# A change to a kernel

A Trainium2 kernel in raw Bass. Each change is traced through the code before it is run; then its result is given, and at the end why.

## The inputs

From the reference program:

~~~python
D_MODEL = 1024
BATCH = 1
SEQ = 1024
DEPTH = 1
M_WIDTH = D_MODEL // 2
M_HEADS = 4
M_HEAD_DIM = M_WIDTH // M_HEADS
M_CHUNK = 64
M_CONV = 4
N_WIDTH = D_MODEL - M_WIDTH
N_HEADS = 8
N_KV_GROUPS = 2
N_HEAD_DIM = N_WIDTH // N_HEADS
KV_WIDTH = N_KV_GROUPS * N_HEAD_DIM
CMP_BLOCK = 32
CMP_STRIDE = 16
CMP_HIDDEN = 2 * N_HEAD_DIM
SLC_BLOCK = 64
SLC_TOPK = 16
WINDOW = 512
NSA_Q_BLOCK = 32
ROPE_THETA = 10000.0
MOE_GROUPS = 4
EXPERTS_PER_GROUP = 8
N_EXPERTS = MOE_GROUPS * EXPERTS_PER_GROUP
TOP_K_IN_GROUP = 2
EXPERT_FF = D_MODEL // 2
MOE_ROW_BLOCK = 128
RMS_EPS = 1e-6
IN_WIDTHS = (M_WIDTH, M_WIDTH, M_WIDTH, M_WIDTH, M_HEADS, M_HEADS, N_WIDTH, KV_WIDTH, KV_WIDTH, KV_WIDTH, KV_WIDTH, KV_WIDTH, KV_WIDTH, 3 * N_HEADS)
IN_WIDTH = sum(IN_WIDTHS)
kernel_name = 'hybrid_mlstm_nsa_hmoe_block'
~~~

The reference program's inputs, by name, type and shape:

~~~text
x: float32 [1, 1024, 1024]
c: float32 [1, 1024]
positions: int32 [1, 1024]
ada_w: float32 [1, 1024, 6144]
ada_b: float32 [1, 6144]
norm_mix_pre: float32 [1, 1024]
norm_mix_post: float32 [1, 1024]
norm_ffn_pre: float32 [1, 1024]
norm_ffn_post: float32 [1, 1024]
w_in: float32 [1, 1024, 3360]
mlstm_conv_w: float32 [1, 4, 1024]
mlstm_gate_b: float32 [1, 8]
mlstm_head_norm: float32 [1, 512]
cmp_pe_k: float32 [1, 32, 64]
cmp_w1_k: float32 [1, 2048, 128]
cmp_w2_k: float32 [1, 128, 64]
cmp_pe_v: float32 [1, 32, 64]
cmp_w1_v: float32 [1, 2048, 128]
cmp_w2_v: float32 [1, 128, 64]
w_out: float32 [1, 1024, 1024]
router_grp_w: float32 [1, 1024, 4]
router_grp_b: float32 [1, 4]
router_exp_w: float32 [1, 1024, 32]
router_exp_b: float32 [1, 32]
expert_w1: float32 [1, 32, 1024, 512]
expert_w3: float32 [1, 32, 1024, 512]
expert_w2: float32 [1, 32, 512, 1024]
~~~

## The kernel

This version passes the check below. Parts that the changes do not touch are left out, as marked.

~~~python
from contextlib import ExitStack
import numpy as np
import concourse.bass as bass
from concourse import mybir
F32 = mybir.dt.float32
I32 = mybir.dt.int32
BF16 = mybir.dt.bfloat16
ALU = mybir.AluOpType
ACT = mybir.ActivationFunctionType
AX = mybir.AxisListType
P = 128
S = D = 1024
NT = S // P
KT = D // P
CH = S // 512
HD = 64
NH = 8
MH = 4
MW = 512
NEG = -1e30
EPS = 1e-6
NCMP = 63
NE = 32
NOV = 15
FF = 512
# ... lines 26 to 29 left out
MKT = 12294
# ... lines 31 to 33 left out
QT = RING0 + 8192
KSL, KWN, KCT = QT + 4096, QT + 5120, QT + 6144
VV = QT + 8224
MQT = VV + 2048
YM = MQT + 4096
# ... lines 39 to 41 left out
MH_SCALE = float(np.float32(P ** -0.5))
# ... lines 43 to 67 left out
        before = [("xT2", t - 1, 0), ("xT2", t - 1, 1)] if t else []
# ... lines 69 to 95 left out
def build(nc, d, out):
    JOB = job_list()
    ITEMS = ring_items(d)
    with ExitStack() as ctx:
        def sem(name):
            return ctx.enter_context(nc.semaphore(name))
        arena = ctx.enter_context(nc.sbuf_tensor("arena", [P, WORDS], F32))
        ps = ctx.enter_context(nc.psum_tensor("ps", [P, 8, 512], F32))
        def view(at, *shape, parts=P):
            n = int(np.prod(shape))
            v = arena[0:parts, at:at + n]
            if len(shape) == 2:
                v = v.rearrange("p (a b) -> p a b", b=shape[1])
            if len(shape) == 3:
                v = v.rearrange("p (a b c) -> p a b c", b=shape[1], c=shape[2])
            return v
        small = [SMALL]
        def tiny(*shape, parts=P, dt=F32):
            at = small[0]
            small[0] += int(np.prod(shape))
            assert small[0] <= WORDS
            v = view(at, *shape, parts=parts)
            return v if dt is F32 else v.bitcast(dt)
# ... lines 119 to 124 left out
        qT = view(QT, 4, S)
        kslT, kwnT = view(KSL, S), view(KWN, S)
        pairs_kv = [view(KCT + 1040 * a, 1040) for a in range(2)]
        vv = view(VV, NT, 4 * HD)
        yn, ym = view(MQT, NT, MW), view(YM, NT, MW)
# ... lines 130 to 145 left out
        wts, kw = [temp(MH, P) for _ in range(2)], [temp(MH, P) for _ in range(2)]
        num, inter = [temp(MH, P + 1) for _ in range(2)], [temp(MH, P + 1) for _ in range(2)]
        state = [temp(MH, P + 1) for _ in range(2)]
        junk_h = temp(MH, P)
# ... lines 150 to 157 stand in the diff
        mod = tiny(48)
        scale1, shift1, scale2, shift2 = (tiny(KT) for _ in range(4))
        sc_col = tiny(KT)
        ones = tiny(1)
        ada_sum = [view(at_, 4, 512) for at_ in (CONV, YM + 2048, CONV)]
        sum_sq, rstd = tiny(NT), tiny(NT)
        gate_b = tiny(8)
# ... lines 165 to 181 stand in the diff
        hop5 = tiny(8, 2, parts=4)
        gm32 = tiny(1, parts=32)
        vec = view(V1 + 2048, P, parts=124)
        hid = temp(2, 2, 64)
        pos_i, pos_f, ang, turns = view(MKT, S).bitcast(I32), view(MKT + S, S), view(MKT + 2 * S, S), view(MKT + 3 * S, S)
# ... lines 187 to 208 left out
        hbias_ready = sem("hbias_ready")
        decay_in, decay_masked, decay_exp = sem("decay_in"), sem("decay_masked"), sem("decay_exp")
# ... lines 211 to 222 stand in the diff
        xt = [view(E0 + D * i, D) for i in range(2)]
        yT = [view(E0 + D * (2 + i), KT, P) for i in range(2)]
# ... lines 225 to 255 left out
        hots, before, prefix, rank = route(NT, NE), route(NT, NE), route(NT, NE), route(NT, NE)
# ... lines 257 to 262 left out
        w13 = [[view(W + 4096 * n, KT, FF) for n in range(2)] for W in (W0, W1)]
        w2s = [view(W + 8192, 4, D) for W in (W0, W1)]
# ... lines 265 to 275 left out
        y2 = [view(W0 + D * (NG + i), D) for i in range(NG)]
        junk_g = view(W0 + 2 * NG * D, D)
# ... lines 278 to 285 stand in the diff
        x_sq, x_ms, x_sqrt, xn2_done = sem("x_sq"), sem("x_ms"), sem("x_sqrt"), sem("xn2_done")
        xn_stored = [sem(f"xn_stored{i}") for i in range(2)]
        exp_args, exps_done, hots_ready, slots_hot = sem("exp_args"), sem("exps_done"), sem("hots_ready"), sem("slots_hot")
        w13_in = [[sem(f"w{2 * n + 1}_in{i}") for n in range(2)] for i in range(2)]
        w2_in = [sem(f"w2_in{i}") for i in range(2)]
# ... lines 291 to 299 left out
        idx_seen, store_seen = sem("idx_seen"), sem("store_seen")
# ... lines 301 to 360 stand in the diff
            j = JOB[name]
            if j >= 8:
                eng.wait_ge(bank_read[j % 8], j // 8)
            return bank(name)
        def ready(eng, name):
            eng.wait_ge(psum_ready, JOB[name] + 1)
            return bank(name)
        def read(ins, name):
            ins.then_inc(bank_read[JOB[name] % 8], 1)
        def was_read(eng, name):
            eng.wait_ge(bank_read[JOB[name] % 8], JOB[name] // 8 + 1)
# ... lines 372 to 375 left out
        def end_stage(eng, k):
            eng.drain().then_inc(stage_end[k], 1)
            eng.wait_ge(stage_end[k], 4)
        def chain(eng, step):
            count = [0]
            def link(ins):
                count[0] += 1
                ins.then_inc(step, 1)
                eng.wait_ge(step, count[0])
# ... lines 385 to 390 left out
        def _(sp):
            rows = [(0, "ada_b"), (48, "norm_mix_pre"), (56, "norm_mix_post"), (64, "norm_ffn_pre"),
                    (72, "norm_ffn_post"), (80, "c"), (88, "mlstm_head_norm")]
            for at_row, name in rows:
                src = d[name].rearrange("(r p) -> r p", p=P)
                sp.dma_start(vec[at_row:at_row + src.shape[0], :], src).then_inc(vec_in, 16)
            sp.dma_start(vec[92:124, :], d["mlstm_conv_w"].rearrange("j (r p) -> (j r) p", p=P)).then_inc(vec_in, 16)
            def load_ring(i):
# ... lines 399 to 402 left out
                for col, part, src in ITEMS[i]:
# ... lines 404 to 406 left out
                    with nc.allow_non_contiguous_dma(reason="gate weights are 8 and 24 columns"):
                        sp.dma_start(dst[:, :, col:col + src.shape[2]], src).then_inc(ring_in[i % 3], 16)
# ... lines 409 to 412 left out
            with nc.allow_non_contiguous_dma(reason="small gate weights and columns, once"):
                for a, n in enumerate("kv"):
                    src = d["cmp_pe_" + n].rearrange("(j o) d -> o d j", o=2)
                    for o in range(2):
                        sp.dma_start(pairs_kv[a][o * HD:(o + 1) * HD, S:S + 16], src[o]).then_inc(const_in, 16)
            sp.dma_start(w2c[:, 0, :], d["cmp_w2_k"]).then_inc(const_in, 16)
            sp.dma_start(w2c[:, 1, :], d["cmp_w2_v"]).then_inc(const_in, 16)
            sp.dma_start(gate_b, d["mlstm_gate_b"].broadcast_to([P, 8])).then_inc(const_in, 16)
            sp.dma_start(freq, d["rope_cols"]).then_inc(const_in, 16)
            sp.dma_start(pos_i, d["positions"].broadcast_to([P, S])).then_inc(const_in, 16)
# ... lines 423 to 425 left out
            sp.dma_start(bc, d_nmx.rearrange("r l -> (r l)").rearrange("(a n) -> a n", a=1).broadcast_to([P, 32 * P])
                         .rearrange("p (h c l) -> p h c l", h=MH, c=NT)).then_inc(decay_in, 16)
            sp.dma_start(a_old, d_old.rearrange("r a -> a r").broadcast_to([P, 32])).then_inc(decay_in, 16)
# ... lines 429 to 437 stand in the diff
            sp.dma_start(b_router[:, 0:4], d["router_grp_b"].broadcast_to([P, 4])).then_inc(router_in, 16)
            sp.dma_start(b_router[:, 4:36], d["router_exp_b"].broadcast_to([P, NE])).then_inc(router_in, 16)
            sp.wait_ge(pool_e, 1)
            for b in range(NE, NB):
                sp.dma_start(d_y[b * P:(b + 1) * P, :].rearrange("p (a n) -> p a n", a=4),
                             zero_row.unsqueeze(1).broadcast_to([P, 4, 256])).then_inc(y_zeroed, 16)
# ... lines 444 to 449 stand in the diff
                    sp.dma_start(xt[t % 2], d["x"][(t + 2) * P:(t + 3) * P, :]).then_inc(xt_in[t % 2], 16)
                sp.wait_ge(xn2_done, t + 1)
                sp.dma_start(d_xn[t * P:(t + 1) * P, :], xn2[t % 2]).then_inc(xn_stored[t % 2], 16)
            sp.dma_start(w13[1][0], d["expert_w1"][1].rearrange("(k p) n -> p k n", p=P)).then_inc(w13_in[1][0], 16)
# ... lines 454 to 456 left out
            sp.dma_start(w13[1][1], d["expert_w3"][1].rearrange("(k p) n -> p k n", p=P)).then_inc(w13_in[1][1], 16)
            sp.wait_ge(stage_end["E"], 4)
            sp.wait_ge(xg_in[0], 16)
            sp.dma_start(w2s[1], d["expert_w2"][1].rearrange("(k p) n -> p k n", p=P)).then_inc(w2_in[1], 16)
            def load_weights(i, s):
                e = sp.value_load(block_tab[0:1, bass.ds(2 * i + s, 1)], min_val=0, max_val=NE - 1)
                sp.wait_ge(up_part[s], 2 * i + 1)
                for n, name in enumerate(("expert_w1", "expert_w3")):
                    sp.dma_start(w13[s][n], d[name][bass.ds(e, 1)].rearrange("a (k p) n -> p (a k) n", p=P))\
                      .then_inc(w13_in[s][n], 16)
                sp.wait_ge(down_done[s], i + 1)
                sp.dma_start(w2s[s], d["expert_w2"][bass.ds(e, 1)].rearrange("a (k p) n -> p (a k) n", p=P))\
                  .then_inc(w2_in[s], 16)
# ... lines 470 to 481 left out
        def _(pool):
            link = chain(pool, pool_step)
            link(nc.gpsimd.memset(ident, 0.0))
# ... lines 485 to 496 stand in the diff
            pool.wait_ge(psum_ready, JOB["ada03"] + 1)
            nc.gpsimd.memset(conv_raw[:, :, 0:3], 0.0).then_inc(pool_const, 1)
            pool.wait_ge(hop_out, 1)
            with nc.allow_non_contiguous_dma(reason="64 values each"):
# ... lines 501 to 515 left out
            pool.wait_ge(decay_in, 32)
# ... lines 517 to 522 stand in the diff
            link(nc.gpsimd.affine_select(out=upper, in_=ones_sq, compare_op=ALU.is_gt, fill=0.0, base=0,
                                         pattern=[[1, P]], channel_multiplier=-1))
            for v_, n_, b_ in ((iota32, NE, 0), (iota8, 8, 0), (iota4, 4, 0), (iota8m, 8, -64), (iota4m, 4, -64),
                               (iota15, NOV, 0), (iota48, NB, 0), (iota128, P, 0)):
                nc.gpsimd.iota(v_, [[1, n_]], base=b_, channel_multiplier=0, allow_small_or_imprecise_dtypes=True)
# ... lines 528 to 560 left out
        def _(act):
# ... lines 562 to 564 left out
            for c in range(CH):
                for t in range(4 * c, 4 * c + 4):
# ... lines 567 to 569 left out
                    nc.scalar.activation(junk[:, t % 2, :], xn[:, t, :], ACT.Square,
                                         accum_out=sum_sq[:, t:t + 1]).then_inc(sq_done, 1)
# ... lines 572 to 646 left out
            for t in range(NT):
                b = ready(act, ("mv", t))
                read(nc.scalar.activation(v1[:, t, :, 0:P], b.rearrange("p (h n) -> p h n", h=MH), ACT.Copy,
                                          scale=MH_SCALE), ("mv", t))
            act.wait_ge(hop_in, 96)
            for t in range(NT):
                b = ready(act, ("mo", t))
                read(nc.scalar.activation(ym[:, t, :], b, ACT.Sigmoid), ("mo", t))
            end_stage(act, "B")
            for a in range(2):
                act.wait_ge(hbias_ready, a + 1)
                b = ready(act, ("chid", a))
# ... lines 659 to 665 stand in the diff
                    last = nc.scalar.activation(bc[:, h, c, :], bc[:, h, c, :], ACT.Exp,
                                                bias=gcols[:, 0, 8 * h + c:8 * h + c + 1])
                last.then_inc(decay_exp, 1)
            def weigh_keys(c):
# ... lines 670 to 672 left out
                for h in range(MH):
                    r = 8 * h + c
                    last = nc.scalar.activation(kw[c % 2][:, h, :], b[:, P * h:P * h + P], ACT.Copy,
                                                scale=gcols[:, 3, r:r + 1])
                read(last, ("kr", c))
            weigh_keys(0)
            for c in range(NT):
                if c + 2 < NT:
                    weigh_keys(c + 1)
                for p in range(2):
# ... lines 683 to 685 left out
                    for h in range(2):
                        r = 8 * (2 * p + h) + c
                        last = nc.scalar.activation(inter[c % 2][:, 2 * p + h, :], b[:, 129 * h:129 * h + 129], ACT.Copy,
                                                    scale=gcols[:, 1, r:r + 1])
# ... lines 690 to 693 left out
                for h in range(MH):
                    last = nc.scalar.activation(junk_h[:, h, :], num[c % 2][:, h, 0:P], ACT.Square,
                                                scale=inv_den[:, c % 2, h:h + 1], accum_out=ssq4[:, c % 2, h:h + 1])
                last.then_inc(h_sq, 1)
                act.wait_ge(h_sq, c + 1)
                nc.scalar.activation(rs4[:, c % 2, :], ssq4[:, c % 2, :], ACT.Sqrt, scale=1.0 / P,
                                     bias=eps_col).then_inc(h_sqrt, 1)
# ... lines 701 to 730 stand in the diff
                if t >= 2:
                    act.wait_ge(psum_ready, JOB[("out", t - 2, 1)] + 1)
                read(nc.scalar.copy(yT[t % 2][:, 0:4, :], b.rearrange("p (k n) -> p k n", n=P)), ("yT", t, 0))
            def e_router(t):
# ... lines 735 to 737 left out
                for k in range(4):
                    last = nc.scalar.activation(h2T[:, k, :], b[:, P * k:P * k + P], ACT.Identity,
                                                scale=scale2[:, k:k + 1], bias=mod[:, 24 + k:25 + k])
                read(last, ("xT2", t, 0))
            e_turned(0)
            for t in range(NT):
# ... lines 744 to 756 left out
                nc.scalar.activation(junk_e, y_row, ACT.Square, accum_out=ys).then_inc(y_sq, 1)
# ... lines 758 to 761 left out
                nc.scalar.activation(junk_e, x2[:, t, :], ACT.Square, accum_out=xs_).then_inc(x_sq, 1)
# ... lines 763 to 766 left out
            nc.scalar.activation(dg, dg, ACT.Exp).then_inc(exps_done, 1)
            nc.scalar.activation(e2, e2, ACT.Exp).then_inc(exps_done, 1)
# ... lines 769 to 771 left out
            def silu_and_store(i, s):
                act.wait_ge(up_part[s], 2 * i + 2)
                nc.scalar.activation(act1[s], ps[:, 2, :], ACT.Silu).then_inc(silu_part[s], 1)
# ... lines 775 to 803 left out
        def _(pe):
# ... lines 805 to 903 left out
            for g in range(2):
                last = nc.tensor.matmul(b[HD * g:HD * g + HD, 0:NCMP], w2c[:, 0, :], hid[:, 0, g, 0:NCMP],
                                        start=True, stop=True)
            last_of(last)
# ... lines 908 to 914 stand in the diff
                at_c = slice(P * c, P * c + P)
                b = claim(pe, ("S", c))
# ... lines 917 to 932 left out
            for c in range(NT):
# ... lines 934 to 942 left out
                else:
# ... lines 944 to 1023 stand in the diff
                dgr = diag[i].rearrange("p k n -> p (k n)")
# ... lines 1025 to 1128 left out
        def _(dve):
# ... lines 1130 to 1257 left out
            for i, n in enumerate(("mq", "mk")):
                dst = (mqT, mkT)[i]
                for j in range(4):
# ... lines 1261 to 1265 left out
                    for s in range(1, 4):
                        ins = V.scalar_tensor_tensor(dst[:, j, :], conv_raw[:, m % 2, s:s + S], tap(s), dst[:, j, :],
# ... lines 1268 to 1270 left out
                    ins.then_inc(conv_done, 1)
# ... lines 1272 to 1283 left out
            link(V.tensor_tensor(gm_col[:, 1, :], mod[:, 40:48], cols[:, 72:80], ALU.mult))
            for a in range(2):
# ... lines 1286 to 1292 stand in the diff
                if c >= 2:
                    dve.wait_ge(psum_ready, JOB[("num", c - 2, 1)] + 1)
                read(V.tensor_tensor(wts[c % 2], b.rearrange("p (h n) -> p h n", h=MH), bc[:, :, c, :], ALU.mult),
                     ("S", c))
# ... lines 1297 to 1339 left out
            normalise(NT - 1)
# ... lines 1341 to 1385 stand in the diff
                ins = V.tensor_tensor(diag[i], bc_id, gm_col[:, i, :].unsqueeze(2).broadcast_to([P, KT, P]), ALU.mult)
            ins.then_inc(diag_ready, 1)
            for i, dst in enumerate((gm_row, gf_row)):
# ... lines 1389 to 1579 left out
~~~

## The check

Each version is built for the chip and then run in the instruction-level simulator with its race detector on. The run must end, and the outputs must be finite and agree with the reference within bounds. A version can fail by a data race, a semaphore race, a deadlock, NaN or inf, wrong values, a read of memory that it has not written, or a refusal by the build. The simulator fills memory that was never written with NaN and refuses most reads of bytes that still belong to an earlier tile.

## Change 1, to the kernel above

~~~diff
--- before.py
+++ after.py
@@ -150,8 +150,6 @@
         ident = tiny(P)
         ident_b = tiny(P // 2).bitcast(BF16)
         masks_at = small[0]
-        causal = tiny(P // 2).bitcast(BF16)
-        behind = tiny(P // 2).bitcast(BF16)
         cmask = tiny(NT * HD // 2).bitcast(BF16).rearrange("p (t n) -> p t n", n=HD)
         masks_end = small[0]
         cols = tiny(124)
@@ -165,17 +163,18 @@
         sgate = tiny(NT, 24)
         gcols = tiny(4, 32)
         a_old = tiny(32)
-        k_cmp = tiny(64)
-        v_cmp = tiny(2, HD)
+        k_pair = tiny(2, HD)
+        v_pair = tiny(2, HD)
         w2c = tiny(2, HD)
         hbias = tiny(2)
         freq = tiny(2)
         gm_col = tiny(2, KT)
         inv_den, ssq4, rs4, factor = (tiny(2, MH) for _ in range(4))
         eps_col = tiny(1)
-        nmax = tiny(4, 4)
-        sums = tiny(2, 3, 4)
-        rsum = tiny(3, 4)
+        nmax = tiny(8)
+        nmax_c = tiny(8)
+        sums = tiny(2, 3, 8)
+        rsum = tiny(3, 8)
         hop = tiny(2, parts=32)
         hop2 = tiny(3, parts=32)
         hop4 = tiny(8, 2, parts=4)
@@ -211,12 +210,13 @@
         h_den, h_sq, h_sqrt, state_zero = sem("h_den"), sem("h_sq"), sem("h_sqrt"), sem("state_zero")
         NB = 48
         small[0], late_end = masks_at, masks_end
-        probs = {"s": [view(MKT + S * h, S) for h in range(4)],
-                 "w": [view(MKT + 4 * S + 640 * h, 640) for h in range(4)],
-                 "c": [view(KCT + HD * h, HD) for h in range(4)]}
-        probs_T = [view(MKT + 4 * S + 4 * 640 + 512 * i, 512) for i in range(2)]
-        out_T = view(MKT + 5 * S + 4 * 640, 512)
-        scaled = view(KCT + 1280, 4, 2, HD)
+        probs = {"s": [[view(S * (4 * g + h), S) for h in range(4)] for g in range(2)],
+                 "w": [[view(MKT + 640 * (4 * g + h), 640) for h in range(4)] for g in range(2)]}
+        probs_c = view(KCT, 4, 2, HD)
+        probs_T = [[view(MKT + 5120 + 512 * (2 * i + g), 512) for g in range(2)] for i in range(2)]
+        out_T = [view(MKT + 7168 + 512 * k, 512) for k in range(2)]
+        scaled = [view(KCT + 512 + 512 * k, 8, HD) for k in range(2)]
+        mask_s, mask_w = view(10240, S), view(10240 + S, 640)
         zero_row = view(KCT + 1792, 256)
         ones_sq, upper = view(MKT + 9472, P), view(MKT + 9600, P)
         E0 = MKT
@@ -278,8 +278,9 @@
         d_xn = nc.dram_tensor("d_xn", (S, D), F32).ap()
         d_y = nc.dram_tensor("d_y", (NB * P, D), F32).ap()
         scores_ready, row_max, probs_ready = sem("scores_ready"), sem("row_max"), sem("probs_ready")
-        turned_ready, turned_read = sem("turned_ready"), [sem(f"turned_read{i}") for i in range(2)]
+        turn_done, turned_read = [[sem(f"{n}{g}") for g in range(2)] for n in ("turn_done", "turned_read")]
         pv_done, out_copied, heads_done = sem("pv_done"), sem("out_copied"), sem("heads_done")
+        out_turned, outs_read = sem("out_turned"), sem("outs_read")
         wout_scaled, pool_e, router_in, xt_in = sem("wout_scaled"), sem("pool_e"), sem("router_in"), [sem(f"xt_in{i}") for i in range(2)]
         diag_ready = sem("diag_ready")
         y_sq, y_ms, y_sqrt, x2_done = sem("y_sq"), sem("y_ms"), sem("y_sqrt"), sem("x2_done")
@@ -301,60 +302,79 @@
         y_in = [sem(f"y_in{i}") for i in range(4)]
         g_scaled, g_added, g_sq, g_sqrt, g_done = (sem(n) for n in ("g_scaled", "g_added", "g_sq", "g_sqrt", "g_done"))
         out_stored = [sem(f"out_stored{i}") for i in range(4)]
-        def key_blocks(x, kind):
-            t = x // 2
+        def key_blocks(t, kind):
             return [0] if kind == "c" else list(range(max(0, t - 4) if kind == "w" else 0, t + 1))
-        def key_count(x, kind):
-            return min(NCMP, 8 * (x // 2) + 7) if kind == "c" else P * len(key_blocks(x, kind))
-        def heads_of(kind):
-            return [None] if kind == "c" else [0, 1, 2, 3]
-        EVENTS, UNIT, TURN, PV_AT, LAST_TURN = [], {}, {}, {}, {}
+        def key_count(t, kind):
+            return P * len(key_blocks(t, kind))
+        EVENTS, UNIT, SCORES_AT, PV_AT = [], {}, {}, {}
+        BANKS, FREE_AT = {}, {}
+        TURN, TURNED_AT, LAST_TURN, BANK_BEFORE = {}, {}, {}, {}
+        units, bank_users, pairs = [0], {}, [0]
+        turned_count, bank_holder = [0, 0], [None, None]
         def event(*e):
             if e[0] == "scores":
-                UNIT[e[1:]] = len(UNIT)
-            if e[0] in ("turn", "out_turn"):
-                TURN[e] = len(TURN)
-                LAST_TURN[e[1:3]] = len(TURN)
+                _, t, kind, h = e
+                SCORES_AT[e[1:]] = len(SCORES_AT)
+                UNIT[e[1:]] = units[0]
+                if kind == "c":
+                    BANKS[e[1:]] = [pairs[0] % 2]
+                elif key_count(t, kind) <= 512:
+                    BANKS[e[1:]] = [pairs[0] % 2, 2 + pairs[0] % 2]
+                else:
+                    BANKS[e[1:]] = [0, 1, 2, 3]
+                pairs[0] += 1
+                FREE_AT[e[1:]] = max(bank_users.get(b, 0) for b in BANKS[e[1:]])
+                units[0] += 1 if kind == "c" else 2
+                for b in BANKS[e[1:]]:
+                    bank_users[b] = units[0]
+            if e[0] == "turn":
+                TURN[e[1:]] = len(TURN)
+                for g in range(1 if e[2] == "c" else 2):
+                    BANK_BEFORE[(e, g)] = bank_holder[g]
+                    turned_count[g] += 1
+                    TURNED_AT[(e[1:], g)] = turned_count[g]
+                    LAST_TURN[(e[1], e[2], g)] = turned_count[g]
+                    bank_holder[g] = e
+            if e[0] == "out_turn":
+                for g in range(2):
+                    BANK_BEFORE[(e, g)] = bank_holder[g]
+                    bank_holder[g] = e
             if e[0] == "values":
                 PV_AT[e[1:]] = len(PV_AT)
             EVENTS.append(e)
-        phases = [(x, kind) for x in range(2 * NT) for kind in "scw"]
-        def scores_during(x, kind):
-            ahead = {"c": [], "s": [(x, "w")], "w": [(x + 1, "s"), (x + 1, "c")] if x + 1 < 2 * NT else []}[kind]
-            return [(*phase, h) for phase in ahead for h in heads_of(phase[1])]
-        for kind in "sc":
-            for h in heads_of(kind):
-                event("scores", 0, kind, h)
-        for x, kind in phases:
-            blocks = key_blocks(x, kind)
-            nxt = scores_during(x, kind)
-            event("turn", x, kind, 0)
-            for b in range(len(blocks)):
-                if b + 1 < len(blocks):
-                    event("turn", x, kind, b + 1)
-                for j, n in enumerate(nxt):
-                    if j * len(blocks) // len(nxt) == b:
-                        event("scores", *n)
-                event("values", x, kind, b)
-                if kind == "s" and b == 0 and x:
-                    event("out_turn", x - 1, "o")
-            if kind == "w":
-                event("out_copy", x)
-        event("out_turn", 2 * NT - 1, "o")
-        def scores(u):
-            return ps[:, 2 * (u % 2):2 * (u % 2) + 2, :].rearrange("p a b -> p (a b)")
-        def evacuate_turned(eng, copy, e, mine):
-            q = TURN[e]
-            if q % 2 != mine:
-                return
-            _, x, kind, b = e
-            eng.wait_ge(turned_ready, q + 1)
+        steps = [(t, kind, b) for t in range(NT) for kind in "scw" for b in range(len(key_blocks(t, kind)))]
+        def scores_during(t, kind, b, n_blocks):
+            ahead = {"s": [(t, "c", None)] + [(t, "w", h) for h in range(4)], "c": [],
+                     "w": [(t + 1, "s", h) for h in range(4)] if t + 1 < NT else []}[kind]
+            spread = max(n_blocks - 1, 1) if kind == "w" else n_blocks
+            return [n for j, n in enumerate(ahead) if j * spread // len(ahead) == b]
+        for h in range(4):
+            event("scores", 0, "s", h)
+        event("turn", *steps[0])
+        for i, (t, kind, b) in enumerate(steps):
+            n_blocks = len(key_blocks(t, kind))
+            now = scores_during(t, kind, b, n_blocks)
+            after = steps[i + 1] if i + 1 < len(steps) else None
+            first = [n for n in now if after and n[0:2] == after[0:2]]
+            for n in first:
+                event("scores", *n)
+            if after:
+                event("turn", *after)
+            for n in now:
+                if n not in first:
+                    event("scores", *n)
+            if kind == "s" and b == 0 and t:
+                event("out_turn", t - 1)
+            event("values", t, kind, b)
+            if kind != "c" and b == n_blocks - 1:
+                event("out_copy", t, kind)
+        event("out_turn", NT - 1)
+        def evacuate_turned(eng, copy, e, g):
+            q = TURN[e[1:]]
+            eng.wait_ge(turn_done[g], TURNED_AT[(e[1:], g)])
             if q >= 2:
-                before = [PV_AT[f[1:]] for f in TURN if TURN[f] == q - 2 and f[0] == "turn"]
-                if before:
-                    eng.wait_ge(pv_done, before[0] + 1)
-            rows = key_count(x, kind) if kind == "c" else P
-            copy(probs_T[q % 2][0:rows, :], ps[0:rows, 4 + q % 2, :]).then_inc(turned_read[q % 2], 1)
+                eng.wait_ge(pv_done, q - 1)
+            copy(probs_T[q % 2][g], ps[:, 4 + g, :]).then_inc(turned_read[g], 1)
         def bank(name):
             return ps[:, JOB[name] % 8, :]
         def claim(eng, name):
@@ -429,9 +449,6 @@
             for i in range(IT_WOUT, IT_WOUT + 2):
                 load_ring(i)
             sp.wait_ge(stage_end["C"], 4)
-            for n, name in enumerate(("expert_w1", "expert_w3")):
-                sp.dma_start(w13[0][n], d[name][0].rearrange("(k p) n -> p k n", p=P)).then_inc(w13_in[0][n], 16)
-            sp.dma_start(w2s[0], d["expert_w2"][0].rearrange("(k p) n -> p k n", p=P)).then_inc(w2_in[0], 16)
             with nc.allow_non_contiguous_dma(reason="router weights, once"):
                 sp.dma_start(w_router[:, :, 0:4], d["router_grp_w"].rearrange("(k p) n -> p k n", p=P)).then_inc(router_in, 16)
                 sp.dma_start(w_router[:, :, 4:36], d["router_exp_w"].rearrange("(k p) n -> p k n", p=P)).then_inc(router_in, 16)
@@ -444,6 +461,9 @@
             sp.wait_ge(stage_end["D"], 4)
             for t in range(2):
                 sp.dma_start(xt[t], d["x"][t * P:(t + 1) * P, :]).then_inc(xt_in[t], 16)
+            for n, name in enumerate(("expert_w1", "expert_w3")):
+                sp.dma_start(w13[0][n], d[name][0].rearrange("(k p) n -> p k n", p=P)).then_inc(w13_in[0][n], 16)
+            sp.dma_start(w2s[0], d["expert_w2"][0].rearrange("(k p) n -> p k n", p=P)).then_inc(w2_in[0], 16)
             for t in range(NT):
                 sp.wait_ge(x2_done, t + 1)
                 if t + 2 < NT:
@@ -485,12 +505,8 @@
             link(nc.gpsimd.affine_select(out=ident, in_=ident, compare_op=ALU.not_equal, fill=1.0, base=0,
                                          pattern=[[-1, P]], channel_multiplier=1))
             link(nc.gpsimd.tensor_copy(ident_b, ident))
-            link(nc.gpsimd.memset(causal, 0.0))
-            link(nc.gpsimd.affine_select(out=causal, in_=causal, compare_op=ALU.is_ge, fill=NEG, base=0,
-                                         pattern=[[-1, P]], channel_multiplier=1))
-            link(nc.gpsimd.memset(behind, 0.0))
-            link(nc.gpsimd.affine_select(out=behind, in_=behind, compare_op=ALU.is_gt, fill=NEG, base=0,
-                                         pattern=[[1, P]], channel_multiplier=-1))
+            link(nc.gpsimd.memset(k_pair, 0.0))
+            link(nc.gpsimd.memset(v_pair, 0.0))
             link(nc.gpsimd.memset(cmask, 0.0))
             nc.gpsimd.affine_select(out=cmask, in_=cmask, compare_op=ALU.is_ge, fill=NEG, base=-31,
                                     pattern=[[P, NT], [-16, HD]], channel_multiplier=1).then_inc(pool_const, 1)
@@ -517,6 +533,13 @@
             for c in range(NT):
                 nc.gpsimd.affine_select(out=bc[:, :, c, :], in_=bc[:, :, c, :], compare_op=ALU.is_ge, fill=NEG, base=0,
                                         pattern=[[0, MH], [1, P]], channel_multiplier=-1).then_inc(decay_masked, 1)
+            link(nc.gpsimd.memset(mask_s, 0.0))
+            link(nc.gpsimd.memset(mask_w, 0.0))
+            for m in (mask_s[:, S - P:S], mask_w[:, 512:640]):
+                nc.gpsimd.affine_select(out=m, in_=m, compare_op=ALU.is_ge, fill=NEG, base=0,
+                                        pattern=[[-1, P]], channel_multiplier=1)
+            nc.gpsimd.affine_select(out=mask_w[:, 0:P], in_=mask_w[:, 0:P], compare_op=ALU.is_gt, fill=NEG, base=0,
+                                    pattern=[[1, P]], channel_multiplier=-1)
             end_stage(pool, "C")
             nc.gpsimd.memset(zero_row, 0.0).then_inc(pool_e, 1)
             link(nc.gpsimd.memset(ones_sq, 1.0))
@@ -659,7 +682,10 @@
                 read(nc.scalar.activation(hid[:, a, :, :], b[:, 0:P].rearrange("p (g n) -> p g n", g=2), ACT.Silu,
                                           bias=hbias[:, a:a + 1]), ("chid", a))
             b = ready(act, "vcmp")
-            read(nc.scalar.copy(v_cmp[0:NCMP], b[0:NCMP, 0:P].rearrange("p (g n) -> p g n", g=2)), "vcmp")
+            for g in range(2):
+                rows = slice(HD * g, HD * g + NCMP)
+                last = nc.scalar.copy(v_pair[rows, g, :], b[rows, 0:HD])
+            read(last, "vcmp")
             for c in range(NT):
                 act.wait_ge(decay_masked, c + 1)
                 for h in range(MH):
@@ -701,30 +727,29 @@
             end_stage(act, "C")
             for e in EVENTS:
                 if e[0] == "scores":
-                    _, x, kind, h = e
-                    u, n = UNIT[e[1:]], key_count(x, kind)
-                    act.wait_ge(row_max, u + 1)
-                    if x:
-                        act.wait_ge(turned_ready, LAST_TURN[(x - 1, kind)])
-                    if x >= 2:
-                        act.wait_ge(heads_done, x - 1)
-                    k = "csw".index(kind)
+                    _, t, kind, h = e
+                    u = UNIT[e[1:]]
+                    if t >= 2:
+                        act.wait_ge(heads_done, t - 1)
                     if kind == "c":
-                        for h in range(4):
-                            last = nc.scalar.activation(probs["c"][h][:, 0:n], scores(u)[:, HD * h:HD * h + n], ACT.Exp,
-                                                        bias=nmax[:, u % 4, h:h + 1], accum_out=sums[:, x % 2, k, h:h + 1])
+                        act.wait_ge(row_max, u + 1)
+                        nc.scalar.activation(probs_c, probs_c, ACT.Exp).then_inc(probs_ready, 1)
                     else:
-                        last = nc.scalar.activation(probs[kind][h][:, 0:n], scores(u)[:, 0:n], ACT.Exp,
-                                                    bias=nmax[:, u % 4, 0:1], accum_out=sums[:, x % 2, k, h:h + 1])
-                    last.then_inc(probs_ready, 1)
+                        n = key_count(t, kind)
+                        for g in range(2):
+                            act.wait_ge(row_max, u + g + 1)
+                            p_ = probs[kind][g][h][:, 0:n]
+                            nc.scalar.activation(p_, p_, ACT.Exp, scale=-1.0, bias=nmax[:, (u + g) % 8:(u + g) % 8 + 1],
+                                                 accum_out=sums[:, t % 2, "csw".index(kind), 2 * h + g:2 * h + g + 1])\
+                              .then_inc(probs_ready, 1)
                 if e[0] == "turn":
                     evacuate_turned(act, nc.scalar.copy, e, 0)
                 if e[0] == "out_copy":
-                    x = e[1]
-                    act.wait_ge(pv_done, PV_AT[(x, "w", len(key_blocks(x, "w")) - 1)] + 1)
-                    if x:
-                        act.wait_ge(turned_ready, LAST_TURN[(x - 1, "o")])
-                    nc.scalar.copy(out_T, ps[:, 6, :]).then_inc(out_copied, 1)
+                    _, t, kind = e
+                    act.wait_ge(pv_done, PV_AT[(t, kind, len(key_blocks(t, kind)) - 1)] + 1)
+                    if t:
+                        act.wait_ge(out_turned, t)
+                    nc.scalar.copy(out_T["sw".index(kind)], ps[:, 6, :]).then_inc(out_copied, 1)
             end_stage(act, "D")
             def e_turned(t):
                 b = ready(act, ("yT", t, 0))
@@ -908,7 +933,7 @@
             was_read(pe, ("chid", 1))
             b = claim(pe, "vcmp")
             for g in range(2):
-                last = nc.tensor.matmul(b[0:NCMP, HD * g:HD * g + HD], hid[:, 1, g, 0:NCMP], w2c[:, 1, :],
+                last = nc.tensor.matmul(b[HD * g:HD * g + NCMP, 0:HD], hid[:, 1, g, 0:NCMP], w2c[:, 1, :],
                                         start=True, stop=True)
             last_of(last)
             def scores_and_keys(c):
@@ -944,80 +969,84 @@
                     pe.wait_ge(state_zero, 1)
                 heads("int", c, mqT[:, :, P * c:P * c + P], state[c % 2])
             end_stage(pe, "C")
-            def free_turn_bank(q):
-                if q >= 2:
-                    f = [f for f in TURN if TURN[f] == q - 2][0]
-                    if f[0] == "out_turn":
-                        pe.wait_ge(heads_done, f[1] + 1)
-                    else:
-                        pe.wait_ge(turned_read[q % 2], sum(1 for g in TURN if g[0] == "turn" and TURN[g] % 2 == q % 2 and TURN[g] < q))
-                return ps[:, 4 + q % 2, :]
+            def free_turn_bank(e, g):
+                held = BANK_BEFORE[(e, g)]
+                if held is not None and held[0] == "out_turn":
+                    pe.wait_ge(outs_read, held[1] + 1)
+                elif held is not None:
+                    pe.wait_ge(turned_read[g], TURNED_AT[(held[1:], g)])
+                return ps[:, 4 + g, :]
             for e in EVENTS:
                 if e[0] == "scores":
-                    _, x, kind, h = e
-                    t, g = divmod(x, 2)
-                    u, n = UNIT[e[1:]], key_count(x, kind)
-                    half = slice(HD * g, HD * g + HD)
-                    sc = scores(u)
-                    if u >= 2:
-                        pe.wait_ge(probs_ready, u - 1)
+                    _, t, kind, h = e
+                    at_t = slice(P * t, P * t + P)
+                    banks = BANKS[e[1:]]
+                    if FREE_AT[e[1:]]:
+                        pe.wait_ge(row_max, FREE_AT[e[1:]])
                     if kind == "c":
-                        for h in range(4):
-                            nc.tensor.matmul(sc[:, HD * h:HD * h + n], qT[half, h, P * t:P * t + P], k_cmp[half, 0:n],
-                                             start=True, stop=False)
-                            last = nc.tensor.matmul(sc[:, HD * h:HD * h + n], ident_b, cmask[:, t, 0:n], start=False, stop=True)
+                        b = ps[:, banks[0], :]
+                        nc.tensor.matmul(b.rearrange("p (a n) -> p a n", n=HD), ident_b,
+                                         cmask[:, t, :].unsqueeze(1).broadcast_to([P, 8, HD]), start=True, stop=False)
+                        for h_ in range(4):
+                            last = nc.tensor.matmul(b[:, P * h_:P * h_ + P], qT[:, h_, at_t], k_pair.rearrange("p g n -> p (g n)"),
+                                                    start=False, stop=(h_ == 3))
                     else:
                         src = kslT if kind == "s" else kwnT
-                        first = key_blocks(x, kind)[0]
-                        for at_ in range(0, n, 512):
+                        first, n = P * key_blocks(t, kind)[0], key_count(t, kind)
+                        for i, at_ in enumerate(range(0, n, 512)):
                             w = min(512, n - at_)
-                            far = kind == "w" and t >= 4 and at_ == 0
-                            near = at_ + w == n
-                            last = nc.tensor.matmul(sc[:, at_:at_ + w], qT[half, h, P * t:P * t + P],
-                                                    src[half, P * first + at_:P * first + at_ + w],
-                                                    start=True, stop=not (near or far))
-                            if far:
-                                last = nc.tensor.matmul(sc[:, 0:P], ident_b, behind, start=False, stop=not near)
-                            if near:
-                                last = nc.tensor.matmul(sc[:, n - P:n], ident_b, causal, start=False, stop=True)
+                            for g in range(2):
+                                half = slice(HD * g, HD * g + HD)
+                                b = ps[:, banks[g * len(banks) // 2 + i], 0:w]
+                                last = nc.tensor.matmul(b, qT[half, h, at_t], src[half, first + at_:first + at_ + w],
+                                                        start=True, stop=True)
                     last.then_inc(scores_ready, 1)
                 if e[0] == "turn":
-                    _, x, kind, b = e
-                    bank_ = free_turn_bank(TURN[e])
-                    n = key_count(x, kind)
-                    if b == 0:
-                        pe.wait_ge(probs_ready, UNIT[(x, kind, heads_of(kind)[-1])] + 1)
-                    for h in range(4):
-                        w = n if kind == "c" else P
-                        last = nc.tensor.transpose(bank_[0:w, P * h:P * h + P], probs[kind][h][:, P * b:P * b + w], ident)
-                    last.then_inc(turned_ready, 1)
+                    _, t, kind, i = e
+                    if kind == "c":
+                        b = free_turn_bank(e, 0)
+                        pe.wait_ge(probs_ready, UNIT[(t, "c", None)] + 1)
+                        for h in range(4):
+                            last = nc.tensor.transpose(b[:, P * h:P * h + P], probs_c[:, h].rearrange("p g n -> p (g n)"), ident)
+                        last.then_inc(turn_done[0], 1)
+                    else:
+                        b = [free_turn_bank(e, g) for g in range(2)]
+                        for h in range(4):
+                            for g in range(2):
+                                if i == 0:
+                                    pe.wait_ge(probs_ready, UNIT[(t, kind, h)] + g + 1)
+                                last = nc.tensor.transpose(b[g][:, P * h:P * h + P], probs[kind][g][h][:, P * i:P * i + P], ident)
+                                if h == 3:
+                                    last.then_inc(turn_done[g], 1)
                 if e[0] == "values":
-                    _, x, kind, b = e
-                    t, g = divmod(x, 2)
-                    q = TURN[("turn", x, kind, b)]
-                    pe.wait_ge(turned_read[q % 2], sum(1 for f in TURN if f[0] == "turn" and TURN[f] % 2 == q % 2 and TURN[f] <= q))
+                    _, t, kind, i = e
+                    q = TURN[e[1:]]
+                    for g in range(1 if kind == "c" else 2):
+                        pe.wait_ge(turned_read[g], TURNED_AT[(e[1:], g)])
                     if kind == "c":
-                        if x:
-                            pe.wait_ge(heads_done, x)
-                        n = key_count(x, kind)
+                        if t:
+                            pe.wait_ge(heads_done, t)
                         for h in range(4):
-                            last = nc.tensor.matmul(ps[:, 7, HD * h:HD * h + HD], probs_T[q % 2][0:n, P * h:P * h + P],
-                                                    v_cmp[0:n, g, :], start=True, stop=True)
+                            last = nc.tensor.matmul(ps[:, 7, P * h:P * h + P], probs_T[q % 2][0][:, P * h:P * h + P],
+                                                    v_pair.rearrange("p g n -> p (g n)"), start=True, stop=True)
                     else:
-                        if x and kind == "s" and b == 0:
-                            pe.wait_ge(out_copied, x)
-                        lo = HD * "sw".index(kind)
-                        blocks = key_blocks(x, kind)
-                        last = nc.tensor.matmul(ps[lo:lo + HD, 6, :], vv[:, blocks[b], 2 * lo + HD * g:2 * lo + HD * g + HD],
-                                                probs_T[q % 2], start=(b == 0), stop=(b == len(blocks) - 1))
+                        k = "sw".index(kind)
+                        blocks = key_blocks(t, kind)
+                        if i == 0 and (t or k):
+                            pe.wait_ge(out_copied, 2 * t + k)
+                        for g in range(2):
+                            last = nc.tensor.matmul(ps[HD * g:HD * g + HD, 6, :],
+                                                    vv[:, blocks[i], P * k + HD * g:P * k + HD * g + HD],
+                                                    probs_T[q % 2][g], start=(i == 0), stop=(i == len(blocks) - 1))
                     last.then_inc(pv_done, 1)
                 if e[0] == "out_turn":
-                    x = e[1]
-                    bank_ = free_turn_bank(TURN[e])
-                    pe.wait_ge(out_copied, x + 1)
-                    for h in range(4):
-                        last = nc.tensor.transpose(bank_[:, P * h:P * h + P], out_T[:, P * h:P * h + P], ident)
-                    last.then_inc(turned_ready, 1)
+                    t = e[1]
+                    b = [free_turn_bank(e, g) for g in range(2)]
+                    for k in range(2):
+                        pe.wait_ge(out_copied, 2 * t + k + 1)
+                        for h in range(4):
+                            last = nc.tensor.transpose(b[k][:, P * h:P * h + P], out_T[k][:, P * h:P * h + P], ident)
+                    last.then_inc(out_turned, 1)
             end_stage(pe, "D")
             pe.wait_ge(diag_ready, 1)
             for i in range(2):
@@ -1286,7 +1315,10 @@
                 b = ready(dve, ("chid", a))
                 V.tensor_copy(hbias[:, a:a + 1], b[:, P:P + 1]).then_inc(hbias_ready, 1)
             b = ready(dve, "kcmp")
-            read(V.tensor_copy(k_cmp[:, 0:NCMP], b[:, 0:NCMP]), "kcmp")
+            for g in range(2):
+                half = slice(HD * g, HD * g + HD)
+                last = V.tensor_copy(k_pair[half, g, 0:NCMP], b[half, 0:NCMP])
+            read(last, "kcmp")
             def weights(c):
                 dve.wait_ge(decay_exp, c + 1)
                 b = ready(dve, ("S", c))
@@ -1341,45 +1373,60 @@
             end_stage(dve, "C")
             for e in EVENTS:
                 if e[0] == "scores":
-                    _, x, kind, h = e
-                    u, n = UNIT[e[1:]], key_count(x, kind)
-                    dve.wait_ge(scores_ready, u + 1)
-                    if u >= 4:
-                        dve.wait_ge(probs_ready, u - 3)
+                    _, t, kind, h = e
+                    u, banks = UNIT[e[1:]], BANKS[e[1:]]
+                    dve.wait_ge(scores_ready, SCORES_AT[e[1:]] + 1)
                     if kind == "c":
-                        m = nmax[:, u % 4, :]
-                        ins = V.tensor_reduce(m, scores(u)[:, 0:4 * HD].rearrange("p (h n) -> p h n", h=4)[:, :, 0:n], AX.X,
-                                              ALU.max, negate=True)
-                        if x < 2:
-                            link(ins)
-                            ins = V.tensor_scalar(m, m, 1e20, None, ALU.min)
+                        b = ps[:, banks[0], :].rearrange("p (a n) -> p a n", n=HD)
+                        if t:
+                            dve.wait_ge(turn_done[0], LAST_TURN[(t - 1, "c", 0)])
+                        link(V.tensor_reduce(nmax_c, b, AX.X, ALU.max, negate=True))
+                        if t == 0:
+                            link(V.tensor_scalar(nmax_c, nmax_c, 1e20, None, ALU.min))
+                        V.tensor_tensor(probs_c.rearrange("p h g n -> p (h g) n"), b,
+                                        nmax_c.unsqueeze(2).broadcast_to([P, 8, HD]), ALU.add).then_inc(row_max, 1)
                     else:
-                        ins = V.tensor_reduce(nmax[:, u % 4, 0:1], scores(u)[:, 0:n], AX.X, ALU.max, negate=True)
-                    ins.then_inc(row_max, 1)
-                if e[0] == "turn":
+                        n = key_count(t, kind)
+                        mask = mask_w if kind == "w" and t >= 4 else mask_s[:, S - n:S]
+                        for g in range(2):
+                            if t:
+                                dve.wait_ge(turn_done[g], LAST_TURN[(t - 1, kind, g)])
+                            if u + g >= 8:
+                                dve.wait_ge(probs_ready, u + g - 7)
+                            b0 = banks[g * len(banks) // 2]
+                            V.tensor_tensor_reduce(probs[kind][g][h][:, 0:n],
+                                                   ps[:, b0:b0 + 2, :].rearrange("p a n -> p (a n)")[:, 0:n] if n > 512 else ps[:, b0, 0:n],
+                                                   mask, -1.0, 3e38, ALU.add, ALU.min,
+                                                   nmax[:, (u + g) % 8:(u + g) % 8 + 1]).then_inc(row_max, 1)
+                if e[0] == "turn" and e[2] != "c":
                     evacuate_turned(dve, V.tensor_copy, e, 1)
+                if e[0] == "turn" and e[2] == "c":
+                    t = e[1]
+                    dve.wait_ge(probs_ready, UNIT[(t, "c", None)] + 1)
+                    link(V.tensor_reduce(sums[:, t % 2, 0, :], probs_c.rearrange("p h g n -> p (h g) n"), AX.X, ALU.add))
                 if e[0] == "out_turn":
-                    x = e[1]
-                    t, g = divmod(x, 2)
-                    dve.wait_ge(probs_ready, UNIT[(x, "w", 3)] + 1)
-                    s_ = sums[:, x % 2]
+                    t = e[1]
+                    dve.wait_ge(probs_ready, UNIT[(t, "w", 3)] + 2)
+                    s_ = sums[:, t % 2]
                     if t == 0:
                         link(V.tensor_scalar(s_[:, 0, :], s_[:, 0, :], 1e-30, None, ALU.max))
                     link(V.reciprocal(rsum, s_))
-                    link(V.tensor_tensor(rsum, rsum, sgate[:, t, 12 * g:12 * g + 12].rearrange("p (h k) -> p k h", k=3), ALU.mult))
-                    y = yn[:, t, 256 * g:256 * g + 256].rearrange("p (h n) -> p h n", h=4)
-                    dve.wait_ge(pv_done, PV_AT[(x, "c", 0)] + 1)
-                    V.tensor_tensor(y, ps[:, 7, 0:4 * HD].rearrange("p (h n) -> p h n", h=4),
-                                    rsum[:, 0, :].unsqueeze(2).broadcast_to([P, 4, HD]), ALU.mult)
-                    q = TURN[e]
-                    dve.wait_ge(turned_ready, q + 1)
-                    ins = V.tensor_tensor(scaled, ps[:, 4 + q % 2, :].rearrange("p (h k n) -> p h k n", h=4, k=2),
-                                          rsum[:, 1:3, :].rearrange("p k h -> p h k").unsqueeze(3).broadcast_to([P, 4, 2, HD]),
-                                          ALU.mult)
-                    ins.then_inc(heads_done, 1)
-                    dve.wait_ge(heads_done, x + 1)
-                    link(V.tensor_tensor(y, y, scaled[:, :, 0, :], ALU.add))
-                    link(V.tensor_tensor(y, y, scaled[:, :, 1, :], ALU.add))
+                    link(V.tensor_tensor(rsum.rearrange("p k (h g) -> p k h g", g=2), rsum.rearrange("p k (h g) -> p k h g", g=2),
+                                         sgate[:, t, :].rearrange("p (g h k) -> p k h g", g=2, h=4), ALU.mult))
+                    dve.wait_ge(out_turned, t + 1)
+                    for k in range(2):
+                        last = V.tensor_tensor(scaled[k], ps[:, 4 + k, :].rearrange("p (a n) -> p a n", n=HD),
+                                               rsum[:, 1 + k, :].unsqueeze(2).broadcast_to([P, 8, HD]), ALU.mult)
+                    last.then_inc(outs_read, 1)
+                    y = yn[:, t, :].rearrange("p (g h n) -> p h g n", g=2, h=4)
+                    dve.wait_ge(pv_done, PV_AT[(t, "c", 0)] + 1)
+                    V.tensor_tensor(y, ps[:, 7, :].rearrange("p (h g n) -> p h g n", h=4, g=2),
+                                    rsum[:, 0, :].rearrange("p (h g) -> p h g", g=2).unsqueeze(3).broadcast_to([P, 4, 2, HD]),
+                                    ALU.mult).then_inc(heads_done, 1)
+                    dve.wait_ge(outs_read, t + 1)
+                    dve.wait_ge(heads_done, t + 1)
+                    for k in range(2):
+                        link(V.tensor_tensor(y, y, scaled[k].rearrange("p (h g) n -> p h g n", g=2), ALU.add))
             end_stage(dve, "D")
             bc_id = ident.unsqueeze(1).broadcast_to([P, KT, P])
             for i in range(2):
~~~

### Trace

1. The hunks, in order.
- Small area: `causal` and `behind` (64 words each) go; `k_pair`, `v_pair` (128 words each), `nmax` (8), `nmax_c` (8), `sums` (48) and `rsum` (24) come.
- Views: `probs` for "s" at words 0 to 8191, "w" at MKT to MKT+5119, `probs_c` at KCT, `probs_T` at MKT+5120 to 7167, `out_T` at MKT+7168 to 8191, `scaled` at KCT+512 to 1535, masks at 10240 to 11903.
- Semaphores: `turn_done`, `out_turned`, `outs_read`. The event builder is rewritten.
- SP: expert 0 weight loads move behind `stage_end["D"]`.
- Pool: memsets of the pairs and masks. ACT: `v_pair`, stage D. PE: `vcmp`, stage D. DVE: `k_pair`, stage D.

2. Space. MKT=12294, so the masks end at 10240+1024+640=11904, below MKT. `probs["s"]` ends at 8192, below 10240. "w": 8·640=5120, then 2048 of `probs_T`, then 1024 of `out_T`, giving MKT+8192. `zero_row` is KCT+1792 to 2047; `scaled` ends at KCT+1536. `probs_c` is 4·2·64=512 words. VV=QT+8224=KCT+2080, so these clear `vv`. `ones_sq` at MKT+9472 is clear of `out_T`. Small area: net −128, +126+127, about +181 words, under 1 KiB; the total cannot be formed.

3. What lies in words 0 to 12293 in stage C? W0 held `w13[0]`, loaded formerly after stage C, so that region was free in D. `load_ring` for IT_WOUT precedes the wait on stage C; RING0 is hidden, and QT is RING0+8192. MKT+8192 against RING0 is hidden, but the passing version used MKT+5S+2560+512=MKT+8192 as its end too. The end is therefore unchanged.

4. Masks in stage C. Pool writes words 10240 to 11903 after `decay_masked`, before `end_stage(pool,"C")`. Does another engine use those words in C? W0 is hidden. `w13[0]` and `w2s[0]` span W0 to W0+12287, and the passing code loads them only after stage C. If W0=0, they cover 0 to 12287, which includes 10240. That load waited for C, which suggests C uses some of the area; which words is in lines left out (`v1`, `bc`, V1, `temp`). `mlstm` temporaries may be there. The printed lines cannot close it.

5. Mask order on Pool. `link(memset(mask_s))`, `link(memset(mask_w))` wait on `pool_step`. Then three `affine_select` on disjoint slices: `mask_s[896:1024]`, `mask_w[512:640]`, `mask_w[0:128]`. `end_stage` drains and increments `stage_end["C"]`. DVE reads after its own `end_stage`, which needs 4. Closed by `eng.drain().then_inc(stage_end[k], 1)`.

6. Mask meaning. Causal: value = p − i ≥ 0 keeps 0, else NEG. `mask_s[:, S-n:S]` puts the diagonal block last. For w, t<4: n=128(t+1), up to 512, uses `mask_s`. For t≥4: n=640, first block keeps i−p>0, right for a window of 512.

7. Pairs. `k_pair` is zeroed by Pool with `link`, before `pool_const`. DVE writes `k_pair[half, g, 0:63]`; column 63 stays zero. DVE must be ordered behind the memset. The last Pool `affine_select` increments `pool_const` after linked memsets, and `ident` is used by PE under that count; the DVE write follows `ready(dve,"kcmp")`, well downstream of PE's `ident` uses. The engine waits are hidden, yet the chain from `hop_out` and the stage ends covers it. `v_pair[64g:64g+63, g, :]`: other entries zero. Product P(128 queries × 128 (g,n)) with block-diagonal V gives column order (g, d). Right.

8. `vcmp` on PE: `b[HD*g:HD*g+63, 0:64]`, lhsT `hid[:,1,g,0:63]`, 128 partitions contraction. Output starts at partition 0 and 64: legal. Both with `start=True`, different quadrants. ACT reads `b[rows,0:HD]` of 63 rows starting at 64: written. `kcmp` uses the same start partitions.

9. Event order, t=0: four "s" scores; turn(0,s,0); step 0 (s, n_blocks=1): `ahead` is c plus four w, all at b=0. `after`=(0,c,0), so `first`=[(0,c,None)]. Then turn(0,c,0), the w scores, values(0,s,0), out_copy(0,s). Step c: now=[]; turn(0,w,0); values c. Step w: spread 1, now = (1,s,h), after=(1,s,0), all in first; turn(1,s,0); values(0,w,0); out_copy(0,w). Then t=1.

10. "w" with n_blocks≥2: spread=n_blocks−1, so j·spread//4 ≤ spread−1, and all s scores come before the last block. Then at the last block turn(t+1,s,0) follows. For "s" at t=7: n_blocks=8, ahead 5: j·8//5 = 0,1,3,4,6, all before block 7. c at b=0. At t=1: j·2//5=0,0,0,1,1: at b=1 `after` is (1,c,0), first=[] since c was issued at b=0. Good. `n[0:2]==after[0:2]` compares (t,kind): right.

11. Units. c adds 1, s and w add 2. Unit u's row_max increment is the (u+1)th. DVE order follows EVENTS scores, so `row_max` counts match: for g, `u+g+1`. `probs_ready` by ACT likewise: c one, others two. PE waits `UNIT+g+1` for turn: right. `FREE_AT` = units after the last user of that bank, so `row_max ≥` that count. DVE alone reads score banks: the reduction and additions read them, ACT now reads SBUF. For c, both `tensor_reduce` and `tensor_tensor` read before `row_max`. Semaphore increment on the last op; the first was linked. Good.

12. Bank pairing: width ≤512: banks p%2 and 2+p%2; wide: [0,1,2,3], g=0 banks 0,1; g=1 banks 2,3. `banks[g*len//2 + i]`: len 2 → g; len 4 → 2g+i. n=640: i=0 (512), i=1 (128). DVE view `b0:b0+2` flattened [:,0:640]. Written. At n≤512 with t<4: `ps[:, b0, 0:n]`. Row groups 0 and 64 write banks b0 and b0+2: distinct. Score groups with K=64 at different row groups never share a bank.

13. c scores: mask matmul `start=True` over 512 columns with ident_b bf16, broadcast rhs of 8·64, then four matmuls with fp32 K=128, `start=False`. Columns (g,n) at 128h. All bits set, so they accumulate. cmask's 64 columns: column 63 needs q ≥ 16·63+31=1039, always NEG, so column 63 is masked. Mixing dtypes in a group existed before.

14. c softmax: `nmax_c` = −max; t=0 clamps to 1e20, so rows wholly masked give −1e30+1e20, exp 0. At t≥1 every query has a visible block (q≥128). `probs_c` as "p h g n -> p (h g) n" index h·2+g agrees with b's index. ALU.add then Exp: right. DVE `nmax_c` rewrite at t+1: the previous reader `tensor_tensor` on the same queue; the reduce of t+1 comes after score waits; the `row_max` increment of c(t) is passed through PE's bank-free waits. WAW on `probs_c`: wait on `turn_done[0]`, PE finished reading. DVE's own sums read of `probs_c` is linked. ACT's Exp ordered by `turn_done`.

15. Score max for s/w: `tensor_tensor_reduce(out, in0, in1, -1.0, 3e38, add, min, acc)`. Meaning presumably out=(in0 + in1)·(−1), accumulate min from 3e38: nmax = min(−x) = −max(x). ACT: exp(−1·out + nmax)= exp(x − max). Consistent. −(−1e30)=1e30, exp(−1e30)=0. Only one PSUM input, the mask in SBUF: legal. Output fp32. Is every word of `nmax` freed? `u+g>=8` waits `probs_ready ≥ u+g−7`, meaning unit u+g−8 done. Count 8 includes c units, whose slot is unused. Right.

16. Deadlock test on DVE: at score event of u+g, the wait needs ACT at unit u+g−8, whose ACT position precedes it. ACT in order: score events and evacuations. ACT evacuate of turn e needs `turn_done[0]`, PE earlier in EVENTS. All waits point to earlier events? `turn_done[g] ≥ LAST_TURN[(t-1,kind,g)]`: earlier turns. turn(1,s,0) is issued after (1,s,h) scores, and scores (1,s,h) wait for turn(0,s,0): earlier. `heads_done ≥ t−1` at scores t: needs out_turn(t−2). Scores (t,s) are issued in w of t−1, and out_turn(t−2) is at s block 0 of t−1: earlier. PE values c waits `heads_done ≥ t`: out_turn(t−1), at s of t: earlier.

17. DVE's turn-c sum waits on c's probs_ready, and ACT's c event precedes. Is `sums[:, t%2, 0]` read by out_turn(t) before rewrite? Same queue, and `reciprocal` is linked. ACT writes `sums[t%2]` for s,w after `heads_done ≥ t−1`, which DVE increments after the reciprocal of t−2. Good.

18. `evacuate_turned`: q≥2 waits `pv_done ≥ q−1`: turn and values have the same order, so value q−2 done is count q−1. `copy(probs_T[q%2][g], ps[:,4+g,:])`: g=0 ACT, g=1 DVE, separate banks. c uses only g=0.

19. Turn banks. At out_turn(t−1), placed between turn(t,s,1 or c) and values(t,s,0). For both g, the holder is the latest turn; g=1's holder skips c. PE waits `turned_read`. Next turn waits `outs_read ≥ t`, `held[1]+1`. DVE increments `outs_read` after both scaled reads. `last.then_inc` sits only on k=1; the k=0 op ran earlier on VectorE, strict FIFO. A race detector's completion order on one in-order engine covers it, as `last.then_inc` is used throughout.

20. DVE at out_turn(t−1) is after DVE's evacuation of the preceding turn, no cycle. `out_turned` waits for both `out_copied`. `out_copied` 2t+k+1: k=0 s, k=1 w. PE values i==0: waits 2t+k, so the prior bank 6 copy is done. ACT overwrites `out_T` after `out_turned ≥ t`. Out_copy(t,s) follows out_turn(t−1) in order. For t=7: the final out_turn(7) works.

21. Bank 6: two matmuls per block, K=128 (keys), outputs at partitions 0 and 64, start at i=0, disjoint quadrants; lhsT `vv[:, block, 128k+64g ...]`, old offset 2·lo+64g with lo=64k: equal. `out_T[k]` holds (g,d) by (h,q); transposed, columns 128h + 64g + d. `scaled[k]` index a=2h+g, matching `rsum[:,1+k,:]` index 2h+g, matching `sums` slot 2h+g.

22. `rsum` multiply: sgate layout 24 = g·12+h·3+k, as before. The output view is [P,3,4,2], legal 4-D. `rsum`'s rewrite at the next t: reciprocal follows linked y adds. `y` view "p (g h n) -> p h g n" of 512: 4-D. `y` writes then adds after `heads_done`. `scaled` adds after `outs_read`. `factor` of 1,2: `scaled` overwritten after the linked adds.

23. Bank 7: c values wait on heads_done; four outputs of 128 columns, each `start=True`, on one bank: each clears bits, none accumulates. ps[:,7] had 512 columns filled.

24. Stage-boundary check of `zero_row`: Pool writes KCT+1792 after C; `scaled` no longer touches it. KCT to KCT+1535 was `pairs_kv`, read in stage C at the latest. `probs["s"]` first writes come after stage C. Was x/xn or `sgate` inside words 0 to 8191? Formerly words from W0 were overwritten by weights after C; if W0 is 0, dead by then. W0's value is hidden.

25. Weight loads moved behind D: `w13[0]` after probs are dead. `xt` at E0=MKT. Word 12287 < MKT. The SP loads now follow the `xt` loads. PE's use of `w13[0]` waits on `w13_in`. Does any earlier wait need these? SP itself next waits `x2_done`, no dependence on weights. Gathers come later.

26. `ring` loads IT_WOUT before stage C are unchanged. Pool's mask write against `w_out` or `conv_raw`/`bc` regions: the one unseen overlap, from step 4. Words 10240 upward sit at a chosen round offset past 8192, which suggests a deliberately free spot, though no printed line proves it.

27. Weighing. The bank, slot and count arithmetic closes everywhere, and no wait points forward. The riskiest new access is DVE's write of `probs[kind][g][h]` while PE may still transpose the former tile, closed by `dve.wait_ge(turn_done[g], LAST_TURN[(t - 1, kind, g)])`. Residual risk lies in the masks' unseen neighbours in stage C and in `tensor_tensor_reduce` semantics. The forecast is that it passes.

Verdict before the run: it passes the check (chance of passing: 77 in 100).

### Result

The version passed the check. It also gave the right result on a Trainium2 chip.

## Why change 1 passed

A near version deadlocked:

~~~text
DeadlockException: Deadlock detected!
simulate(): machine quiescent with 40 timeline(s) still parked — deadlock:
  core 0 I-1044: parked on SemWait { wait: SyncWait { sync_type: semaphore, id: 161, ant_name: Some("turn_done0"), wait_mode: sem_ge_imm, wait_value: Some(4), wait_reg: None }, receive_overhead_ns: 4 }
  core 0 I-157: parked on SemWait { wait: SyncWait { sync_type: semaphore, id: 148, ant_name: Some("stage_endD"), wait_mode: sem_ge_imm, wait_value: Some(4), wait_reg: None }, receive_overhead_ns: 0 }
[cut]
~~~

From that version to this one:

~~~diff
--- before.py
+++ after.py
@@ -344,18 +344,23 @@
             EVENTS.append(e)
         steps = [(t, kind, b) for t in range(NT) for kind in "scw" for b in range(len(key_blocks(t, kind)))]
-        def scores_during(t, kind):
-            if kind == "s":
-                return [(t, "w", h) for h in range(4)]
-            return [(t + 1, "s", h) for h in range(4)] + [(t + 1, "c", None)] if kind == "w" and t + 1 < NT else []
+        def scores_during(t, kind, b, n_blocks):
+            ahead = {"s": [(t, "c", None)] + [(t, "w", h) for h in range(4)], "c": [],
+                     "w": [(t + 1, "s", h) for h in range(4)] if t + 1 < NT else []}[kind]
+            spread = max(n_blocks - 1, 1) if kind == "w" else n_blocks
+            return [n for j, n in enumerate(ahead) if j * spread // len(ahead) == b]
         for h in range(4):
             event("scores", 0, "s", h)
-        event("scores", 0, "c", None)
         event("turn", *steps[0])
         for i, (t, kind, b) in enumerate(steps):
-            n_blocks, nxt = len(key_blocks(t, kind)), scores_during(t, kind)
-            if i + 1 < len(steps):
-                event("turn", *steps[i + 1])
-            for j, n in enumerate(nxt):
-                if j * n_blocks // len(nxt) == b:
+            n_blocks = len(key_blocks(t, kind))
+            now = scores_during(t, kind, b, n_blocks)
+            after = steps[i + 1] if i + 1 < len(steps) else None
+            first = [n for n in now if after and n[0:2] == after[0:2]]
+            for n in first:
+                event("scores", *n)
+            if after:
+                event("turn", *after)
+            for n in now:
+                if n not in first:
                     event("scores", *n)
             if kind == "s" and b == 0 and t:
~~~

The easiest break is PE's queue order. At t=0 the "w" phase has one block, and the next turn, (1,s,0), reads probabilities made from the scores of (1,s,h). Block 0 of that turn waits on `probs_ready`, so those scores must precede it in EVENTS.

The near version issued `event("turn", *steps[i + 1])` before any scores of the step. PE would stop at turn (1,s,0), with the matmuls it needs still behind it.

The message fits. On bank g=0 the turns are (0,s,0), (0,c,0), (0,w,0), (1,s,0), numbered 1 to 4. `turn_done0` waiting for 4 is therefore ACT's evacuation of (1,s,0), likely I-1044. The cut report does not print PE's wait.

The new lines place the scores in `first = [n for n in now if after and n[0:2] == after[0:2]]` ahead of the turn. `spread = max(n_blocks - 1, 1)` finishes the "s" scores before the last block of a longer "w" phase. The (t,c) scores move into the "s" phase: at t=0 `first` puts them before turn (0,c,0), later b=0 does.

The deciding rule comes from the code: one in-order instruction stream must issue a producer before the wait that depends on it. The Trainium skill supports this with one program counter per engine.

The trace in hindsight. The forecast was right. Steps 9 and 10 decided it, with step 16 checking the other waits.

Step 2 is false: "+126+127, about +181 words". The changes are −128 for the masks, +64 for `k_pair`, 0 for `v_pair`, 0 for `nmax` with `nmax_c`, +24 and +12: net −28.

Step 3 is false where it says that loading `w13[0]` after stage C left "that region" "free in D". The old SP code started those loads right after `stage_end["C"]`, so they filled the region during stage D; this change frees it by moving them behind `stage_end["D"]`.

Step 19 is false: "turn(t,s,1 or c)". From t=1 the "s" phase has at least two blocks, so it is always turn (t,s,1).

Step 24 is false: "`scaled` no longer touches it". The old `scaled` ended at KCT+1791, before `zero_row`.

Steps 4, 24 and 26 rested on left-out lines about W0, and step 15 presumed the meaning of `tensor_tensor_reduce`. The pass settles these doubts for the tested run.

To carry over. When a software pipeline issues the next phase's consumer early, list the event order for the phase with a single block and for the last block of longer ones, and check that every producer on the same engine precedes the consumer's wait.
